# A change to a kernel

A Trainium2 kernel in Tile. Each change is traced through the code before it is run; then its result is given, and at the end why.

## The inputs

From the reference program:

~~~python
D_MODEL = 1024
BATCH = 1
SEQ = 1024
DEPTH = 1
RET_HEADS = 4
RET_DK = 256
RET_DV = 512
RET_CHUNK = 128
RET_QK_W = RET_HEADS * RET_DK
RET_V_W = RET_HEADS * RET_DV
ATT_GROUPS = ((128, 1), (512, 4), (2048, 16))
N_ATT_GROUPS = len(ATT_GROUPS)
ATT_HEADS_PER_GROUP = 4
ATT_HEAD_DIM = 128
ATT_GROUP_W = ATT_HEADS_PER_GROUP * ATT_HEAD_DIM
N_ATT_HEADS = N_ATT_GROUPS * ATT_HEADS_PER_GROUP
REL_BUCKETS = 32
REL_MAX_DIST = 2048
D_FF = 4 * D_MODEL
N_BRANCHES = 2
RMS_EPS = 1e-6
GN_EPS = 1e-5
ROPE_BASE = 10000.0
IN_SIZES = ([RET_QK_W, RET_QK_W, RET_V_W, RET_V_W]
            + [ATT_GROUP_W] * (3 * N_ATT_GROUPS)
            + [D_MODEL] * N_BRANCHES)
IN_COLS = sum(IN_SIZES)
IN_OFFSETS = [sum(IN_SIZES[:i + 1]) for i in range(len(IN_SIZES) - 1)]
kernel_name = "hybrid_retention_dilated_attn_block"
_drawn_inputs = setup_inputs
def setup_inputs(seed: int = 0) -> dict:
    key = jax.random.key(seed)
    ks = jax.random.split(key, 18)
    nrm = jax.random.normal
    f32 = jnp.float32
    return {
        "x": nrm(ks[0], (BATCH, SEQ, D_MODEL), f32),
        "c": nrm(ks[1], (BATCH, D_MODEL), f32),
        "w_ada": nrm(ks[2], (DEPTH, D_MODEL, 6 * D_MODEL), f32) * D_MODEL ** -0.5,
        "b_ada": nrm(ks[3], (DEPTH, 6 * D_MODEL), f32) * 0.02,
        "norm1_g": 1.0 + 0.02 * nrm(ks[4], (DEPTH, D_MODEL), f32),
        "w_in": nrm(ks[5], (DEPTH, D_MODEL, IN_COLS), f32) * D_MODEL ** -0.5,
        "rel_bias": nrm(ks[6], (REL_BUCKETS, N_ATT_HEADS), f32) * 0.5,
        "ret_gn_g": 1.0 + 0.02 * nrm(ks[7], (DEPTH, RET_V_W), f32),
        "ret_gn_b": 0.02 * nrm(ks[8], (DEPTH, RET_V_W), f32),
        "w_ret_out": nrm(ks[9], (DEPTH, RET_V_W, D_MODEL), f32) * RET_V_W ** -0.5,
        "w_att_out": nrm(ks[10], (DEPTH, ATT_GROUP_W, D_MODEL), f32) * ATT_GROUP_W ** -0.5,
        "w_o": nrm(ks[11], (DEPTH, D_MODEL, D_MODEL), f32) * D_MODEL ** -0.5,
        "norm2_g": 1.0 + 0.02 * nrm(ks[12], (DEPTH, D_MODEL), f32),
        "w_ff1": nrm(ks[13], (DEPTH, D_MODEL, D_FF), f32) * D_MODEL ** -0.5,
        "w_ff2": nrm(ks[14], (DEPTH, D_FF, D_MODEL), f32) * D_FF ** -0.5,
        "norm_f_g": 1.0 + 0.02 * nrm(ks[15], (D_MODEL,), f32),
    }
def setup_inputs(seed=0):
    import zlib
    import numpy as np
    out = dict(_drawn_inputs(seed))
    spreads = {}
    factors = {'norm1_g': 5.291,
     'ret_gn_g': 21.418,
     'ret_gn_b': 21.525,
     'norm2_g': 13.749,
     'norm_f_g': 21.063,
     'rel_bias': 14.762}
    for name, (base, spread) in spreads.items():
        noise = np.random.default_rng([zlib.crc32(name.encode()), seed]).standard_normal(out[name].shape)
        drawn = base * np.exp(spread * noise) if base else spread * noise
        out[name] = __import__('jax').numpy.asarray(drawn.astype(out[name].dtype))
    for name, factor in factors.items():
        out[name] = (out[name] * factor).astype(out[name].dtype)
    return out
~~~

## The kernel

This version passes the check below. Parts that the changes do not touch are left out, as marked.

~~~python
import itertools
import math
from contextlib import ExitStack
import numpy as np
import concourse.bass as bass
import concourse.tile as tile
from concourse import mybir
from concourse._compat import with_exitstack
F32 = mybir.dt.float32
F32R = mybir.dt.float32r
AF = mybir.ActivationFunctionType
ALU = mybir.AluOpType
# ... lines 13 to 15 left out
S = 1024
NK = D // P
H = 4
C = 128
NC = S // C
DV = 512
# ... lines 22 to 43 left out
class Steps:
# ... lines 45 to 50 left out
    def add(self, body, loads=(), manual=False):
        self.steps.append((list(loads), body, manual))
    def run(self, pre):
        nc = self.nc
        flat = [ld for loads, _, _ in self.steps for ld in loads]
        raws = {}
        state = {"issued": 0, "used": 0, "hold": len(flat)}
        def issue(hold=None):
            state["hold"] = hold or state["hold"]
            while state["issued"] < min(state["hold"], state["used"] + self.depth):
                i = state["issued"]
                raw = self.pool.tile([P, 1024], F32, tag="raw", name=f"raw{i}")
                src = flat[i][0]
# ... lines 64 to 69 left out
        def prepare(s, room, only=False):
# ... lines 71 to 73 left out
            while len(results[s]) < len(loads):
# ... lines 75 to 79 left out
                elif only:
# ... lines 81 to 83 left out
                results[s].append(prep(raws.pop(state["used"])))
                state["used"] += 1
                issue()
        pre(issue, lambda room: prepare(0, room), self.marks + [len(flat)])
        for s, (loads, body, manual) in enumerate(self.steps):
# ... lines 89 to 91 left out
            if manual:
# ... lines 93 to 106 left out
def block_kernel(ctx, tc, io, stop=None, dbg=None):
    nc = tc.nc
    ctx.enter_context(tc.manual_schedule())
    def fv(t):
        return t.bitcast(F32)
    dram = ctx.enter_context(tc.tile_pool(name="dram", bufs=1, space=bass.MemoryType.DRAM))
# ... lines 113 to 138 left out
    gnv = gnt[:, :32], gnt[:, 32:]
# ... lines 140 to 144 left out
    def split_w(raw):
        hi = whl.tile([P, 1024], F32R, tag="wh", name=raw.name + "h")
        lo = whl.tile([P, 1024], F32R, tag="wl", name=raw.name + "l")
        nc.scalar.copy(hi, raw)
# ... lines 149 to 151 left out
    def mm3(outs, w, xs, first, last, skip=False):
# ... lines 153 to 157 left out
        for o, (xh, xl) in zip(outs, xs):
            nc.tensor.matmul(o, wh, xh, start=False, stop=last, skip_group_check=skip)
# ... lines 160 to 164 left out
    class Blocks:
# ... lines 166 to 170 left out
        def prep(self, *items):
            for q, n in items:
# ... lines 173 to 184 left out
                kind = self.slots.pop(0)
                t = self.place(kind, f"{self.name}w{q}{n}")
                nc.scalar.copy(t[:, :512], src)
# ... lines 188 to 208 left out
        def post(self, q, n):
            a, d, b, c = self.ps[q]
            if n == "11":
                self.t[q] = self.temps(f"{self.name}t{q}")
                nc.scalar.copy(self.t[q][0], a)
# ... lines 214 to 219 left out
            elif n == "12":
                self.out(q, "11", a)
            elif n == "22":
                self.out(q, "21", c, u)
            elif n == "s4":
                self.out(q, "12", u, d)
        def run(self, items, sums, before=lambda q, n: None, after=lambda q, n: None, ahead=()):
            items_ahead = lambda i: i + 1 < len(items) and items[i + 1][1] in ahead
            for i, (q, n) in enumerate(items):
                before(q, n)
                self.mm(q, n)
                if n in ahead:
                    self.post(q, n)
                while sums and len(self.slots) > 1:
                    self.prep(sums.pop(0))
                if not items_ahead(i):
                    self.flush()
                if n not in ahead:
# ... lines 238 to 294 left out
    def startup(issue, prepare, limits):
# ... lines 296 to 301 left out
        xn = [x4(f"xn{b}") for b in range(NC)]
        for b in range(NC):
# ... lines 304 to 319 left out
        for b in range(NC):
# ... lines 321 to 333 left out
        first["lows"].pop(0)()
        mod1(1, (SH1,))
    def bias_rows(g):
# ... lines 337 to 339 left out
        nc.scalar.copy(r, ps)
# ... lines 341 to 355 left out
    def mod_load(i):
        return io["w_ada"][i], mod_prep(i)
    def h1_mods(k):
        sh = mods[:, SH1 + k:SH1 + k + 1]
        nc.vector.tensor_add(sh, sh, vec[:, VC_BADA + SH1 + k:VC_BADA + SH1 + k + 1])
        nc.vector.scalar_tensor_tensor(a1[:, k:k + 1], mods[:, SC1 + k:SC1 + k + 1], bs1[:, k:k + 1],
                                       vec[:, VC_N1 + k:VC_N1 + k + 1], op0=ALU.add, op1=ALU.mult)
    def h1_scale(k, j=None):
# ... lines 364 to 367 left out
        nc.scalar.activation(hh[k][:, ts], t, AF.Identity, bias=mods[:, SH1 + k:SH1 + k + 1])
# ... lines 369 to 396 left out
    R = {}
    def open_ret():
        x_ctx.close()
        R["p"] = ret_ctx.enter_context(tc.tile_pool(name="ret", bufs=1, reuse_waits="tile"))
        R["state"] = R["p"].tile([P, 2, DV], F32, name="state")
        R["sh"] = R["p"].tile([P, 2, DV], F32R, name="stateh")
        R["sl"] = R["p"].tile([P, 2, DV], F32R, name="statel")
    def etile(name, dt=F32):
        return R["p"].tile([P, 1024], dt, tag="E", bufs=11, name=name)
    y_d = dram.tile([P, 4, 8, 512], F32, name="y")
# ... lines 407 to 414 left out
    def copy_block():
        if copies:
            d, src, n, j = copies.pop(0)
            nc.sync.dma_start(d[n][j], io[src][WB[n], j])
            if n == "s3":
                quarter_sums(d, io[src], j)
    def quarter_sums(d, src, j):
        s1, s2, s3, s4 = (d[f"s{i}"][j] for i in (1, 2, 3, 4))
        def add(out, x):
            nc.gpsimd.dma_start(out, x, accum_op=ALU.add, max_dma_last_dim=8192)
        add(s1, src[3, j])
        add(s3, src[0, j])
        nc.gpsimd.dma_start(s2, s1)
        add(s2, src[0, j])
        nc.gpsimd.dma_start(s4, s2)
        add(s4, src[1, j])
    def dma_sum(out, x, y):
        flat = lambda t: t.rearrange("p a b -> p (a b)").rearrange("p (a b) -> p a b", b=2048)
        nc.gpsimd.dma_start(flat(out), flat(x))
        nc.gpsimd.dma_start(flat(out), flat(y), accum_op=ALU.add, max_dma_last_dim=8192)
    def gn_signs():
        for i, v in enumerate((VC_GNG, VC_GNB)):
            nc.vector.tensor_copy(gnv[i][:, :16], vec[:, v:v + 16])
            nc.vector.tensor_scalar_mul(gnv[i][:, 16:], vec[:, v:v + 16], -1.0)
    def result_sums():
        b11, b12, b21, b22 = (y_d[:, i] for i in range(4))
        dma_sum(yt_d["t1"], b11, b12)
        dma_sum(yt_d["t3"], b12, b22)
        dma_sum(yt_d["t2"], yt_d["t1"], b22)
        dma_sum(yt_d["t4"], yt_d["t2"], b21)
    hd = {}
    NG = H * NC
    qk_d = [dram.tile([P, 4, S], F32, name=f"qkd{h}") for h in range(H)]
    v_d = [dram.tile([P, NC, 2, DV], F32, name=f"vd{h}") for h in range(H)]
    def fetch(i):
        h, c = divmod(i, NC)
        if i > 1:
            hd["qk", i] = R["p"].tile([P, 4, C], F32, tag="qk", bufs=4, name=f"qk{h}{c}")
        elif i == 0:
            t = whl.tile([P, 1024], F32, tag="wl", name="qk01").rearrange("p (a b c) -> p a b c", a=2, b=4)
            for j in range(2):
                hd["qk", j] = t[:, j]
                nc.sync.dma_start(t[:, j], qk_d[0][:, :, j * C:(j + 1) * C])
        if i > 1:
            nc.sync.dma_start(hd["qk", i], qk_d[h][:, :, c * C:(c + 1) * C])
        if i > 0:
            v = R["p"].tile([P, 2, DV], F32R, tag="V", bufs=4, name=f"v{h}{c}")
        else:
            v = whl.tile([P, 1024], F32R, tag="wh", name="v00").rearrange("p (a b) -> p a b", a=2)
        hd["v", i] = v
        nc.sync.dma_start(fv(v), v_d[h][:, c])
    def flat(ps):
        return ps.rearrange("p a b -> p (a b)")
    def jit_qk(i):
        src = hd["qk", i]
        if i > 1:
            t = R["p"].tile([P, 2, 4, C], F32R, tag="j", bufs=3, name=f"j{i}")
        else:
            t = whl.tile([P, 1024], F32R, tag=("wh", "wl")[i], name=f"j{i}")
            t = t.rearrange("p (a b c) -> p a b c", a=2, b=4)
        nc.scalar.copy(t[:, 0], src)
        nc.gpsimd.tensor_sub(t[:, 1], src, fv(t[:, 0]))
        hd["j", i] = t
    def s_kt(i):
        p = R["p"]
        g = i
        h, c = divmod(g, NC)
        t = hd["j", g]
        ps = ps_s(f"sT{h}{c}")
        for i in range(2):
            nc.tensor.matmul(ps[:, :2 * C], t[:, 0, 2 + i, :], t[:, :, i, :], start=i == 0, stop=False,
                             skip_group_check=True)
            nc.tensor.matmul(ps[:, :C], t[:, 1, 2 + i, :], t[:, 0, i, :], start=False, stop=i == 1,
                             skip_group_check=True)
        pk = ps_s(f"kT{h}{c}", (P, 2, P)) if c < NC - 1 else None
        if pk is not None:
            for i in range(2):
                nc.tensor.transpose(pk[:, i, :], hd["qk", g][:, 2 + i], ident)
        sm = p.tile([P, C], F32, tag="sm", bufs=1, name=f"sm{h}{c}")
        smh = p.tile([P, C], F32R, tag="smh", bufs=2, name=f"smh{h}{c}")
        sml = p.tile([P, C], F32R, tag="sml", bufs=2, name=f"sml{h}{c}")
# ... lines 496 to 504 stand in the diff
            kl = p.tile([P, 2, P], F32R, tag="kl", bufs=1, name=f"kl{h}{c}")
# ... lines 506 to 511 stand in the diff
        if c == 0:
            hd["on", h] = [etile(f"on{h}{e}") for e in range(4)]
        for e in range(4):
# ... lines 515 to 531 stand in the diff
        nb = R["p"].tile([P, 1], F32, tag="nb", bufs=2, name=f"nb{h}{c}")
        nc.vector.scalar_tensor_tensor(nb, ba[:, 0:1], -1.0, gr, op0=ALU.mult, op1=ALU.mult)
        on = R["p"].tile([P, DV], F32, tag="on", bufs=2, name=f"onm{h}{c}")
        nc.scalar.activation(on, po, AF.Identity, scale=gr, bias=nb)
        hd["o", h, c] = on
    def chunk(h, c, ahead, w=None):
        p = R["p"]
        g = NC * h + c
        if g + 3 < NG:
            fetch(g + 3)
        if c % 4 == 0:
            hd["rgw"] = w
            hd["rgp"] = ps_mm(f"rg{h}{c}")
# ... lines 545 to 556 stand in the diff
            kh, kl = hd["k", g]
            kv = ps_mm(f"kv{h}{c}")
            for i in range(2):
# ... lines 560 to 577 stand in the diff
            for i in range(2):
                mm3([po], (t[:, 0, i, :], t[:, 1, i, :]), [(sh[:, i, :], sl[:, i, :])], i == 0, False)
# ... lines 580 to 586 stand in the diff
        ba = p.tile([P, 2], F32, tag="ba", bufs=2, name=f"ba{h}{c}")
        gr = p.tile([P, 1], F32, tag="gr", bufs=2, name=f"gr{h}{c}")
        nc.vector.bn_stats(bn, po)
        nc.vector.bn_aggr(ba, bn)
# ... lines 591 to 601 stand in the diff
    aq_d = {(p, g, a): dram.tile([P, S], F32, name=f"aqd{p}{g}{a}") for p in range(2) for g in range(3) for a in range(2)}
    h12_d = [dram.tile([P, 2, 512], F32, name=f"h12d{m}") for m in range(4)]
    av = {}
    def av_k(g, k, w):
        ws = slice((k % 2) * 512, (k % 2) * 512 + 512)
        if k == 0:
            av[g] = [ps_s(f"av{g}{c}") for c in range(NC)]
        if g == 0:
            parts = ((hh, 0), (hl, 0), (hh, 1)) if k == 0 else ((hh, 1), (hh, 0), (hl, 0))
            groups = (parts[:1], parts[1:2], parts[2:]) if k == 0 else (parts[:2], parts[2:])
        else:
            parts = ((hh, 1), (hh, 0), (hl, 0))
            groups = (parts,)
        for group in groups:
            for c in range(NC):
                for x, j in group:
                    nc.tensor.matmul(av[g][c], x[k][:, c * C:(c + 1) * C], w[j][:, ws], start=k == 0 and (x, j) == parts[0],
                                     stop=k == NK - 1 and (x, j) == parts[2], skip_group_check=True)
        for c in range(NC) if k == NK - 1 else ():
            if c % 2 == 0:
                t = x4(f"avo{g}{c}")
            o = t[:, DV * (c % 2):DV * (c % 2) + DV]
            nc.scalar.copy(o, av[g][c])
            nc.sync.dma_start(va_d[g][c * C:(c + 1) * C], o)
    def split_first(raw):
        hi = whl.tile([P, 1024], F32R, tag="wh", name=raw.name + "h")
        lo = whl.tile([P, 1024], F32R, tag="wl", name=raw.name + "l")
        nc.scalar.copy(hi, raw)
        first["lows"].append(lambda: nc.vector.tensor_sub(lo, raw, fv(hi)))
        return hi, lo
    split_first.weight = True
    def av_first(kk):
        def body(ahead, w):
            for k in (2 * kk, 2 * kk + 1):
                if k == 0:
                    for j, rb in enumerate(first["rb"]):
                        nc.scalar.copy(rb1[:, 512 * j:512 * j + 512], rb)
                if k % 2 == 0:
                    ahead(1)
                if k + 1 < NK:
                    h1_mods(k + 1)
                    h1_scale(k + 1)
                    if first["lows"]:
                        first["lows"].pop(0)()
                        h1_low(k + 1)
                        if k + 2 < NK:
                            mod1(k + 2)
                    elif k + 2 < NK:
                        mod1(k + 2, (SC1,))
                        h1_low(k + 1)
                        mod1(k + 2, (SH1,))
                    else:
                        h1_low(k + 1)
                if k in (6, 7):
                    avb_split(k - 6)
                av_k(0, k, w)
                if k == 3:
                    first["release"]()
                if k == 4:
                    for g in range(3):
                        nc.sync.dma_start(brow_d[g], bias_cut(rows, g)[:12])
                    avb_load(0)
                    avb_load(1)
                    for j in range(2):
                        avb_fetch(4, j)
                if k == 5:
                    for j in range(2):
                        avb_sum(j, "s1")
                    avb_load(2)
                    avb_load(3)
                if k == NK - 1:
                    for m in range(4):
                        nc.sync.dma_start(h12_d[m][:, 0], fv(hh[2 * m][:, 512:]))
                        nc.sync.dma_start(h12_d[m][:, 1], fv(hl[2 * m][:, 512:]))
                    sh = mods[:, SH1:SH1 + NK].rearrange("p (m j) -> p m j", j=2)
                    nc.vector.tensor_sub(dsh1, sh[:, :, 0], sh[:, :, 1])
        return body
    XA = {}
    for m in range(4):
        XA["11", m] = hh[2 * m][:, :512], hl[2 * m][:, :512]
# ... lines 682 to 684 left out
    def sums_of_h(name):
        low = None
        for m in range(4):
# ... lines 688 to 690 left out
            sh = mods[:, SH1 + k:SH1 + k + 1]
# ... lines 692 to 694 left out
            elif name == "t3":
                r = e1
                nc.vector.scalar_tensor_tensor(r, e1, dsh1[:, m:m + 1], o1, op0=ALU.add, op1=ALU.subtract)
            elif name == "t2":
                r = o1
                nc.vector.scalar_tensor_tensor(r, o1, sh, e0, op0=ALU.add, op1=ALU.add)
            else:
                r = o0
                nc.vector.scalar_tensor_tensor(r, o0, sh, o1, op0=ALU.add, op1=ALU.subtract)
# ... lines 704 to 709 left out
            nc.scalar.copy(hi, r)
# ... lines 711 to 740 left out
    def avb_split(m, j=None):
# ... lines 742 to 745 left out
        else:
            raw = AB.pop(("w", m) if j is None else ("w", m, j))
        hi, lo = avb_tile(n, "h", f"abh{n}"), avb_tile(n, "l", f"abl{n}")
        nc.scalar.activation(hi, raw, AF.Copy, scale=sign)
# ... lines 750 to 772 left out
    def avb_post(i, p):
# ... lines 774 to 778 left out
        if n in ("11", "s2"):
            nc.scalar.copy(r1, ps)
# ... lines 781 to 786 left out
        elif n == "s3":
            nc.vector.tensor_sub(r2, r2, ps)
        elif n == "22":
# ... lines 790 to 795 left out
    def av_blocks(ahead):
# ... lines 797 to 827 left out
    PAIRS = [{"r": r_pairs, "a": a_pairs, "g": g_pairs, "s": s_pairs}[i].pop(0) for i in "rsrarsrarsrarsraggagga"]
# ... lines 829 to 848 left out
    def a_out(q, n, x, y=None):
# ... lines 850 to 857 left out
        elif pair[0] == "a" and pair[1] == 2:
# ... lines 859 to 867 left out
        if n in ("12", "21"):
            if pair[0] == "g":
                dst = gate_d[GATES[2 * pair[1] + i]]
            elif pair[0] == "s":
                dst = srg_d[pair[1]][i]
            elif pair[0] == "a":
# ... lines 874 to 877 left out
    def rotate(q):
        _, t, h = PAIRS[q]
        u, v = BA.t[q]
        for hf in range(2):
            hs = slice(512 * hf, 512 * hf + 512)
# ... lines 883 to 891 left out
    gate_d = [dram.tile([P, S], F32, name=f"gated{i}") for i in range(16)]
    BA = Blocks("qa", XA, ["x"] * 4 + ["wh", "wl"] * 3, lambda kind: True, a_place, a_two, a_temps, a_out)
    def queries_keys(ahead):
# ... lines 895 to 898 left out
        while len(BA.slots) > 1:
            BA.prep(sums.pop(0))
# ... lines 901 to 905 left out
        def after(q, n):
# ... lines 907 to 912 left out
            if n == ORDER[-1] and PAIRS[q][0] == "r":
                while turns:
                    drain(turns.pop())
# ... lines 916 to 922 left out
        while turns:
            drain(turns.pop())
        values(ahead)
    VPLAN = {"11": ("11", 1, "a"), "12": ("21", 1, "b"), "s1": ("t1", 1, "c"), "s2": ("t2", -1, "a"),
             "s3": ("t3", -1, "a"), "22": ("t4", -1, "a"), "s4": ("22", 1, "c")}
    VSEQ = [(hp, n) for hp in range(2) for n in VPLAN]
    V = {"post": []}
    def v_place(i, part, j):
        name = f"vw{part}{i}{j}"
        return whl.tile([P, 1024], F32R, tag="w" + part, name=name) if i % 3 == 1 and i < 13 else x4(name, F32R)
    def v_load(i):
        hp, n = VSEQ[i]
        for j in range(2):
            lo = V["w", i, j] = v_place(i, "l", j)
            nc.sync.dma_start(fv(lo), wv_d[n][2 * hp + j])
    def v_w(i, j):
        lo, hi, sign = V["w", i, j], v_place(i, "h", j), float(VPLAN[VSEQ[i][1]][1])
        nc.scalar.activation(hi, fv(lo), AF.Copy, scale=sign)
        V["w", i, j] = hi, lo
        V["low", i, j] = lo, hi, sign
    def v_low(i, j):
        lo, hi, sign = V.pop(("low", i, j))
        if sign > 0:
            nc.vector.tensor_sub(lo, fv(lo), fv(hi))
        else:
            nc.vector.scalar_tensor_tensor(lo, fv(lo), -1.0, fv(hi), op0=ALU.mult, op1=ALU.subtract)
    def v_mm(i, p):
        hp, n = VSEQ[i]
        x, _, bank = VPLAN[n]
        new = n in ("11", "12", "s1")
        if new:
            V["ps", bank, p] = ps_s(f"v{bank}{hp}{p}")
        for m in range(4):
            xh, xl = (t[:, p * P:p * P + P] for t in XA[x, m])
            wh, wl = (t[:, 512 * (m % 2):512 * (m % 2) + 512] for t in V["w", i, m // 2])
            mm3([V["ps", bank, p]], (xh, xl), [(wh, wl)], new and m == 0, m == 3, True)
    def v_post(i, p):
        hp, n = VSEQ[i]
        ps = V["ps", VPLAN[n][2], p]
        if n == "11":
            V["r", p] = x4(f"vr{hp}{p}", F32R)
        r1, r2 = (fv(V["r", p])[:, 512 * j:512 * j + 512] for j in range(2))
        if n in ("11", "s2"):
            nc.scalar.copy(r1, ps)
            return
        if n == "s1":
            nc.scalar.mul(r2, ps, -1.0)
            return
        t = V["r", p].rearrange("p (a b) -> p a b", a=2)
        if n != "s4" and i > len(VSEQ) - 4:
            t = x4(f"vo{i}{p}", F32R).rearrange("p (a b) -> p a b", a=2)
        elif n != "s4":
            t = wraw.tile([P, 2, DV], F32R, tag="raw", name=f"vo{i}{p}")
        if n == "22":
            nc.scalar.mul(t[:, 0], ps, -1.0)
            nc.vector.scalar_tensor_tensor(t[:, 1], ps, -1.0, fv(t[:, 0]), op0=ALU.mult, op1=ALU.subtract)
        else:
            src, dst = {"12": (r1, r1), "s3": (r2, r2), "s4": (r1, r2)}[n]
            (nc.vector.tensor_sub if n == "s3" else nc.vector.tensor_add)(dst, src, ps)
            nc.scalar.copy(t[:, 0], dst)
            nc.vector.tensor_sub(t[:, 1], dst, fv(t[:, 0]))
        blk = {"12": "11", "s4": "12", "s3": "22", "22": "21"}[n]
        nc.sync.dma_start(v_d[2 * hp + int(blk[0]) - 1][:, p + 4 * (int(blk[1]) - 1)], fv(t))
    later_mods = [G1 + k for k in range(NK)] + [SH2 + k for k in range(NK)] + \
                 [SC2 + k for k in range(NK)] + [G2 + k for k in range(NK)]
    def v_mod(i):
        t, j = cs[:, i % 2], VMODS[i]
        nc.vector.scalar_tensor_tensor(t, t, 1.0, cb, op0=ALU.mult, op1=ALU.mult, accum_out=mods[:, j:j + 1])
        nc.vector.tensor_add(mods[:, j:j + 1], mods[:, j:j + 1], vec[:, VC_BADA + j:VC_BADA + j + 1])
    VMODS = [later_mods.pop(0) for _ in range(len(VSEQ) - 1)]
    def values(ahead):
        last = len(VSEQ) - 1
        for j in range(2):
            v_low(0, j)
        for i, (hp, n) in enumerate(VSEQ):
            if i + 2 <= last:
                v_load(i + 2)
            if i < last:
                nc.sync.dma_start(cs[:, i % 2], io["w_ada"][VMODS[i]])
            for p in range(4):
                v_mm(i, p)
                if V["post"]:
                    v_post(*V["post"].pop())
                V["post"].append((i, p))
                if p < 2 and i < last:
                    v_w(i + 1, p)
                    if p:
# ... lines 1010 to 1016 stand in the diff
                if i == last - 2 and p == 3:
                    first["release"]()
                if i == last - 1 and p in (1, 2):
                    jit_qk(p - 1)
                if i == last - 1 and p == 3:
                    ahead(2)
                if i == last and p == 0:
                    for m in range(4):
                        nc.gpsimd.dma_start(hh[2 * m][:, 512:], h12_d[m][:, 0])
                        nc.gpsimd.dma_start(hl[2 * m][:, 512:], h12_d[m][:, 1])
        v_post(*V["post"].pop())
        open_ret()
        for g in (1, 2):
            fetch(g)
        s_kt(0)
        banks(False)
    for kk in range(4):
        steps.add(av_first(kk), [(io["w_av"][kk], split_first)], manual=True)
    steps.mark()
    steps.add(av_blocks, manual=True)
    steps.add(queries_keys, manual=True)
    for h in range(H):
# ... lines 1039 to 1045 stand in the diff
    def open_att():
        ret_ctx.close()
        r0.close()
        A["r1"] = right_ctx.enter_context(tc.tile_pool(name="right1", bufs=1, side="right", reuse_waits="tile"))
        A["p"] = att_ctx.enter_context(tc.tile_pool(name="att", bufs=1, reuse_waits="tile"))
    def ring(name, dt=F32R):
        return A["p"].tile([P, 1024], dt, tag="ring", bufs=8, name=name)
    GW = (1920, 1536, 1024)
    def pslice(g, t, blk):
        if g == 0:
            return (t[:, 0:128], 1) if blk == 0 else (t[:, 128 + 256 * (blk - 1):128 + 256 * blk], 2)
        if g == 1:
            r, n = blk // 2, blk % 2
            return (t[:, 384 * r:384 * r + 128], 1) if n == 0 else (t[:, 384 * r + 128:384 * r + 384], 2)
        return t[:, 128 * blk:128 * (blk + 1)], 1
    def tok(g, blk):
        return slice(128 * blk, 128 * blk + 128)
    def keys(g, blk):
        if g == 0 and blk > 0 or g == 1 and blk % 2 == 1:
            return slice(128 * (blk - 1), 128 * (blk + 1))
        return tok(g, blk)
    def by_blocks(ps, g):
        v = flat(ps)
        if g == 1:
            return v.rearrange("p (n i r) -> p r n i", n=2, r=4)
        if g == 2:
            return v.rearrange("p (i r) -> p r i", r=8)
        return v
    def shaped(t, g):
        if g == 1:
            return t.rearrange("p (r n i) -> p r n i", r=4, n=2)
        if g == 2:
            return t.rearrange("p (r i) -> p r i", r=8)
        return t
    SB = {
        0: [[1, 2], [3, 4], [5, 6], [7, 0]],
        1: [[1, 3], [5, 7], [0, 2, 4, 6]],
        2: [[0, 1, 2, 3], [4, 5, 6, 7]],
    }
    def bias_load(pair):
        bt = A["p"].tile([P, 1280], F32, tag="bias", name=f"bias{pair}")
        A["bias"] = bt
        for g in range(3):
            for a in range(2):
                src = bias_d[g][2 * pair + a]
                if g < 2:
                    dst = bt[:, 512 * g + 256 * a:512 * g + 256 * a + 256]
                    off, w = 127, 256
                else:
                    dst = bt[:, 1024 + 128 * a:1024 + 128 * a + 128]
                    off, w = 255, 128
                ap = bass.AP(tensor=src.tensor, offset=src.offset + off, ap=[[383, 128], [1, w]])
                nc.sync.dma_start(dst, ap)
    def bias_of(g, a, full):
        bt = A["bias"]
        if g < 2:
            b = bt[:, 512 * g + 256 * a:512 * g + 256 * a + 256]
            return b if full else b[:, 128:256]
        return bt[:, 1024 + 128 * a:1024 + 128 * a + 128]
    def q_prep(pair, g, a):
        def prep(raw):
            hi, lo = ring(f"qh{pair}{g}{a}"), ring(f"ql{pair}{g}{a}")
            nc.scalar.mul(hi, raw, QSCALE)
            nc.vector.scalar_tensor_tensor(lo, raw, QSCALE, fv(hi), op0=ALU.mult, op1=ALU.subtract)
            A["q", g, a] = (hi, lo)
        return prep
    def k_split(pair, g, a, ps):
        hi, lo = ring(f"kh{pair}{g}{a}"), ring(f"kl{pair}{g}{a}")
        src, h_, l_ = by_blocks(ps, g), shaped(hi, g), shaped(lo, g)
        nc.scalar.copy(h_, src)
        nc.vector.tensor_sub(l_, src, fv(h_))
        A["k", g, a] = (hi, lo)
    def scores_gen(pair, g, a):
        p = A["p"]
        (qh, ql), (kh, kl) = A["q", g, a], A["k", g, a]
        t = p.tile([P, GW[g]], F32, tag=f"P{g}", bufs=2, name=f"P{pair}{g}{a}")
        A["P", g, a] = t
        for bank in SB[g]:
            ps = ps_s(f"sc{pair}{g}{a}{bank[0]}")
            col = 0
# ... lines 1126 to 1133 left out
            if all(x[1] == n for x in cols):
# ... lines 1135 to 1137 left out
                elif g == 1:
# ... lines 1139 to 1149 left out
    def scores_end(pair, g, a):
        p, t, st = A["p"], A["P", g, a], A["st"]
        if g == 0:
            nc.vector.reduce_max(st[:, g, 0:1, a], t[:, 0:128], axis=AX.X)
            nc.vector.reduce_max(st[:, g, 1:8, a], t[:, 128:].rearrange("p (b x) -> p b x", b=7), axis=AX.X)
        elif g == 1:
            tv = t.rearrange("p (r x) -> p r x", r=4)
            sv = st[:, g].rearrange("p (r n) x -> p r n x", n=2)
            nc.vector.reduce_max(sv[:, :, 0, a], tv[:, :, 0:128], axis=AX.X)
            nc.vector.reduce_max(sv[:, :, 1, a], tv[:, :, 128:384], axis=AX.X)
        else:
            nc.vector.reduce_max(st[:, g, :, a], t.rearrange("p (b x) -> p b x", b=8), axis=AX.X)
        ng = p.tile([P, 8], F32, tag="ng", bufs=2, name=f"ng{pair}{g}{a}")
        nc.vector.tensor_scalar_mul(ng, st[:, g, :, a], -1.0)
        for blk in range(8):
            v = pslice(g, t, blk)[0]
            nc.scalar.activation(v, v, AF.Exp, bias=ng[:, blk:blk + 1], accum_out=st[:, g, blk, 2 + a:3 + a])
    def v_rows(pair, g, j):
# ... lines 1168 to 1170 left out
        elif g == 1:
# ... lines 1172 to 1183 left out
    def v_split(pair, g):
        for j in range(2):
            lo = A["l", g, j]
            hi = v_tile(pair, g, j, "vh")
            nc.scalar.copy(hi, fv(lo))
# ... lines 1189 to 1195 left out
    def natural(t, g, x):
        if g == 0:
            ap = [[x, P], [P * x, 8], [1, x]]
        elif g == 1:
# ... lines 1200 to 1205 left out
    def stats_out(pair, g):
# ... lines 1207 to 1209 left out
        nc.sync.dma_start(natural(d, g, 4), blocks(A["st"][:, g], g))
        nc.sync.dma_start(A["stn"][:, g], natural(d, 0, 4))
    def weights(pair):
        p, st = A["p"], A["st"]
        stn = [st[:, 0], A["stn"][:, 1], A["stn"][:, 2]]
# ... lines 1215 to 1217 left out
        sm = p.tile([P, 8, 2], F32, tag="ssum", name=f"ssum{pair}")
# ... lines 1219 to 1226 left out
        nc.vector.tensor_add(sm, pr[:, 0], pr[:, 1])
        nc.vector.tensor_add(sm, sm, pr[:, 2])
        nc.vector.reciprocal(sm, sm)
        for g in range(3):
            nc.vector.tensor_mul(wt[:, g], wt[:, g], sm)
# ... lines 1232 to 1253 left out
    def pv_tr(pair, g, a, bank):
# ... lines 1255 to 1261 left out
        nc.scalar.copy(ph[:, :n], pt[:, :n])
# ... lines 1263 to 1282 left out
    def pv_end(pair, g, a, acc):
        f = flat(acc)
        sumt = A["P", 0, a][:, :1024]
        if g == 0:
            nc.scalar.copy(sumt, f)
# ... lines 1288 to 1291 left out
        if g == 2:
# ... lines 1293 to 1295 left out
            nc.scalar.copy(ah, sumt)
            nc.vector.tensor_sub(al, sumt, fv(ah))
            A["att", h] = (ah, al)
    def pv(pair, *groups):
# ... lines 1300 to 1310 left out
        for item in items:
# ... lines 1312 to 1315 left out
            if len(queue) == 3:
                yield mm(*queue.pop(0))
# ... lines 1318 to 1331 left out
    def att_step(pair, i):
        g, a = combos[i]
        def body(*args):
# ... lines 1335 to 1338 left out
            if i > 0:
                last = combos[i - 1]
                weave(gen, NK, scores_gen(pair, *last), len(SB[last[0]]), lag=2)
            elif pair == 0:
                args[0](1, True)
                normed(NG - 1)
                for _ in range(4):
                    next(gen)
                on_T(H - 1, NC - 2)
                on_T(H - 1, NC - 1)
                drain(gen)
                u_final(H - 1)
# ... lines 1351 to 1355 left out
            if i == 0:
                A["st"] = A["p"].tile([P, 3, 8, 4], F32, tag="st", name=f"st{pair}")
                bias_load(pair)
            k_split(pair, g, a, ps)
            if i > 0:
                scores_end(pair, *last)
                if last[1] == 1:
                    stats_out(pair, last[0])
        return body
    def cover_step(pair, n):
        i = COVER[pair][n]
        def body(*args):
# ... lines 1368 to 1377 left out
            elif n == 1:
                drain(at(gen, 4, lambda: v_split(pair, 0)))
            elif n == 2:
# ... lines 1381 to 1391 left out
            nc.scalar.activation(t, flat(ps), AF.Sigmoid)
            nc.sync.dma_start(gate_d[i], t)
        return body
    for pair in range(2):
        for i, (g, a) in enumerate(combos):
            steps.add(att_step(pair, i),
                      [wsplit(io["w_ak"][g * 4 + 2 * pair + a])] +
                      ([(aq_d[pair, *combos[i - 1]], q_prep(pair, *combos[i - 1]))] if i > 0 else []),
                      manual=i == pair == 0)
        for n in range(len(COVER[pair])):
            more = [(aq_d[pair, *combos[-1]], q_prep(pair, *combos[-1]))] if n == 0 else []
            steps.add(cover_step(pair, n), more + [wsplit(io["w_gate"][len(COVER[0]) * pair + n])], manual=n == 2)
# ... lines 1404 to 1406 left out
    def gate_step(w):
# ... lines 1408 to 1414 left out
        nc.scalar.activation(t, flat(ps), AF.Sigmoid)
# ... lines 1416 to 1423 left out
    def open_mh():
# ... lines 1425 to 1429 left out
        sh = mods[:, SH2:SH2 + NK].rearrange("p (m j) -> p m j", j=2)
        nc.vector.tensor_sub(dsh, sh[:, :, 0], sh[:, :, 1])
# ... lines 1432 to 1436 left out
    def att_out_step(j):
        def body(w):
# ... lines 1439 to 1454 left out
            for f in range(2):
# ... lines 1456 to 1458 left out
                nc.vector.tensor_mul(m, m, flat(ps))
# ... lines 1460 to 1463 left out
    Q = {"ps": {}, "post": [], "last": [], "todo": []}
    def r_x_load(i):
        n, c = RSEQ[i]
        b = RPLAN[n][0]
        src = y_d[:, YB.index(b)] if b in YB else yt_d[b]
# ... lines 1469 to 1471 left out
    def r_x(i, j):
        for m in (2 * j, 2 * j + 1):
            lo, hi, sign = Q["x", i, m], mh(f"rh{i}{m}"), float(RPLAN[RSEQ[i][0]][1])
            nc.scalar.activation(hi, fv(lo), AF.Copy, scale=sign)
            r_low(lo, hi, sign)
            Q["x", i, m] = hi, lo
    def r_low(*now):
        Q["last"].append(now)
        if len(Q["last"]) > 1 or not now:
            lo, hi, sign = Q["last"].pop(0)
# ... lines 1482 to 1485 left out
    def r_flush():
        while Q["last"]:
            lo, hi, sign = Q["last"].pop(0)
# ... lines 1489 to 1505 left out
    def r_w(i, s):
        lo, hi = Q["w", i, s], r_place(i, "h", s)
        nc.scalar.copy(hi, fv(lo))
# ... lines 1509 to 1520 left out
    def r_post(n, p):
# ... lines 1522 to 1532 left out
        if n in ("11", "s1", "s2"):
            nc.scalar.copy(dst, ps)
        else:
            (nc.vector.tensor_add if n == "12" else nc.vector.tensor_sub)(dst, dst, ps)
    def r_gate_load(blk):
        for j in range(2):
            t = G["mp"].tile([P, 2, 512], F32, tag="rl", bufs=2, name=f"ga{blk}{j}")
            for e in range(2):
                hf = int(blk[1]) - 1
                nc.sync.dma_start(t[:, e], gate_d[4 * j + 2 * e + int(blk[0]) - 1][:, 512 * hf:512 * hf + 512])
            Q["ga", blk, j] = t
    def r_final(blk, p):
        i, hf = 2 * p + int(blk[0]) - 1, int(blk[1]) - 1
        hs = slice(512 * hf, 512 * hf + 512)
# ... lines 1547 to 1554 left out
    def r_split(blk, p):
        i, hf = 2 * p + int(blk[0]) - 1, int(blk[1]) - 1
        m = G[1, i][:, 512 * hf:512 * hf + 512]
        if blk == "21":
            t = A["r1"].tile([P, S], F32R, tag="att", bufs=8, name=f"m{i}{hf}")
            hi, lo = t[:, :512], t[:, 512:]
        else:
            hi, lo = mh(f"mh{i}{hf}"), mh(f"ml{i}{hf}")
        nc.scalar.copy(hi, m)
        nc.vector.tensor_sub(lo, m, fv(hi))
        G["m", i, hf] = hi, lo
    DONE = {"s4": "12", "s3": "22", "12": "11"}
    def ret_out(ahead):
# ... lines 1568 to 1570 left out
        for i, (n, c) in enumerate(RSEQ):
# ... lines 1572 to 1578 left out
            for p in range(4):
                r_mm(i, p)
                if Q["post"]:
                    r_post(*Q["post"].pop())
# ... lines 1583 to 1586 left out
                elif p > 1 and i + 2 < len(RSEQ):
# ... lines 1588 to 1592 left out
                if i == len(RSEQ) - 1:
# ... lines 1594 to 1598 left out
                    if p == 1:
                        ahead(1)
# ... lines 1601 to 1608 left out
    steps.add(ret_out, manual=True)
# ... lines 1610 to 1623 left out
    def wo_step(hf, f):
        def body(w):
            if hf == 0 and f < 4:
                r_split("12", f)
                r_split("22", f)
            if hf == 0 and 0 < f < 5:
                w1_load((f - 1) % 2, 1 + (f - 1) // 2)
            if (hf, f) in EARLY:
                BF.prep(*EARLY[hf, f])
            if hf == 1 and f in (5, 6):
                w1_load(2, f - 4)
            hs = slice(512 * hf, 512 * hf + 512)
            ps = ps_s(f"wo{hf}{f}")
            ks = (0, 2, 4, 6, 1, 3, 5, 7)
            for k in ks:
                mm3([ps], wk(w, k), [G["m", k, hf]], k == 0, k == 7)
            if hf == 1 and f == 0:
                G["rs"] = rstd_rows(G["acc", "n20"], "n20", G["mp"])
            if hf == 1 and f == 1:
                G["rb"] = rstd_bcast(G["rs"], 0, 4, "n20")
            if hf == 1 and 1 < f < 7:
# ... lines 1645 to 1648 left out
            norm_acc(x, f, f"n2{hf}", G["mp"])
# ... lines 1650 to 1655 left out
    def h2_first(ks):
        def low():
            k, t, lo, hi = G.pop("h2low")
            nc.vector.scalar_tensor_tensor(lo, t, mods[:, SH2 + k:SH2 + k + 1], fv(hi), op0=ALU.add, op1=ALU.subtract)
        for k in ks:
# ... lines 1661 to 1663 left out
            nc.scalar.activation(hi, t, AF.Identity, bias=mods[:, SH2 + k:SH2 + k + 1])
# ... lines 1665 to 1670 left out
    for hf in range(2):
        for f in range(8):
            steps.add(wo_step(hf, f), [wsplit(io["w_o"][f])])
# ... lines 1674 to 1679 left out
    def w1_load(q, part):
        if q < 2:
            t = G["p"].tile([P, 1024], F32, tag="g1", bufs=8, name=f"w1r{q}{part}")
        elif q < 3:
# ... lines 1684 to 1698 left out
    def f_out(q, n, x, y=None):
# ... lines 1700 to 1709 left out
        if n in ("12", "21"):
# ... lines 1711 to 1713 left out
            elif i == 0:
# ... lines 1715 to 1717 left out
    def a_sums(q, part):
# ... lines 1719 to 1724 left out
        else:
            nc.vector.tensor_sub(r[:, 0], o[:, 512:], e[:, 512:])
            nc.vector.scalar_tensor_tensor(r[:, 1], M.pop(("t2", q)), -1.0, o[:, :512], op0=ALU.mult,
# ... lines 1728 to 1731 left out
    def x_split(name, m, src, pool, tag, bufs, k=None):
# ... lines 1733 to 1738 left out
        if k is None:
            nc.scalar.copy(hi, src)
            return lambda: nc.vector.tensor_sub(lo, src, fv(hi))
        sh = mods[:, SH2 + k:SH2 + k + 1]
        nc.scalar.activation(hi, src, AF.Identity, bias=sh)
        return lambda: nc.vector.scalar_tensor_tensor(lo, src, sh, fv(hi), op0=ALU.add, op1=ALU.subtract)
    def ff1(ahead):
# ... lines 1746 to 1860 left out
    def b_flush():
        if B["low"]:
            lo, src, hi = B["low"].pop()
            nc.vector.tensor_sub(lo, src, fv(hi))
    def b_split(hi, lo, src):
        nc.scalar.copy(hi, src)
# ... lines 1867 to 1886 left out
    def b_w(i, p):
# ... lines 1888 to 1895 left out
        elif n[0] == "s":
# ... lines 1897 to 1918 left out
    def second_ahead(n):
# ... lines 1920 to 1923 left out
        elif n == "s1":
# ... lines 1925 to 1928 left out
        elif n == "s3":
# ... lines 1930 to 1932 left out
        elif n == "12":
            for p in range(4):
                b_w(1, p)
        elif n == "22":
            b_load(1)
    def ff2_blocks(ahead):
        for i, (c, n) in enumerate(SEQ):
# ... lines 1940 to 1951 left out
            for p in range(4):
# ... lines 1953 to 1957 left out
                if B["post"]:
                    b_post(*B["post"].pop())
                B["post"].append((i, p))
                if i == len(SEQ) - 1 and p == 1:
                    b_flush()
                    ahead(1)
        b_flush()
        b_post(*B["post"].pop())
    def a_prep(t):
        def prep(raw):
            hi, lo = b_tiles(f"a{t}")
            nc.scalar.copy(hi, raw)
# ... lines 1970 to 1972 left out
    def ff2(c, j):
        def body(w):
            xs = [halves(*M["a", 4 * c + k]) for k in range(4)]
            for f in range(2):
                i = 2 * j + f
                ps = [ps_s(f"f2{c}{i}{hf}") for hf in range(2)]
                k4_mm(ps, w, f, xs)
                for hf in range(2):
                    x = G["x1", i][:, 512 * hf:512 * hf + 512]
                    nc.vector.scalar_tensor_tensor(x, ps[hf], mods[:, G2 + i:G2 + i + 1], x, op0=ALU.mult, op1=ALU.add)
# ... lines 1983 to 1985 left out
    def last_prep(j):
        def prep(raw):
            for f in range(2):
                src = raw[:, 512 * f:512 * f + 512]
                hi, lo = mh(f"wlh{j}{f}"), mh(f"wll{j}{f}")
                nc.scalar.copy(hi, src)
# ... lines 1992 to 2046 left out
    steps.add(ff1, manual=True)
    steps.add(ff2_blocks, manual=True)
# ... lines 2049 to 2122 left out
def pack(x, c, w_ada, b_ada, norm1_g, w_in, rel_bias, ret_gn_g, ret_gn_b,
         w_ret_out, w_att_out, w_o, norm2_g, w_ff1, w_ff2, norm_f_g):
    A = np.asarray
# ... lines 2126 to 2129 left out
    a = {
        "xT": np.ascontiguousarray(A(x)[0].T).reshape(NK, P, S),
        "c": A(c).reshape(1, D),
        "x": A(x)[0].reshape(NC, P, D),
# ... lines 2134 to 2172 left out
~~~

## The check

Each version is built for the chip and then run in the instruction-level simulator with its race detector on. The run must end, and the outputs must be finite and agree with the reference within bounds. A version can fail by a data race, a semaphore race, a deadlock, NaN or inf, wrong values, a read of memory that it has not written, or a refusal by the build. The simulator fills memory that was never written with NaN and refuses most reads of bytes that still belong to an earlier tile. Tile gives a tile its slot at its first write; tiles of one tag take their slots in the order in which the code first writes them, while other ready work may be reordered; a deadlock over slots is found when the kernel is built. The race detector takes semaphore waits and drains, with what follows from them, as order. Queue order serves between TensorE's matmuls and transposes, except in the row-tile case below; on another engine it does not order a compute instruction's write after an earlier compute instruction's read, whatever the distance. It also counts as data races, when nothing orders them, two engines on one PSUM bank and 32-partition quadrant, reads included; two matmuls from different row tiles of one tiling mode into one bank and quadrant; and two Pool instructions in which different Q7 cores both read or both write the same 16 partitions, the cores being counted from each operand's start partition. A wait on an engine's compute instruction covers its earlier compute instructions. Most reads of SBUF or PSUM bytes last written under another tensor's name are refused, padding included.

## Change 1, to the kernel above

~~~diff
--- before.py
+++ after.py
@@ -496,9 +496,6 @@
         nc.scalar.copy(sm, ps[:, :C])
         nc.vector.tensor_add(sm, sm, ps[:, C:2 * C])
         nc.vector.tensor_mul(sm, sm, decay[:, h * C:(h + 1) * C])
-        nc.scalar.copy(smh, sm)
-        nc.vector.tensor_sub(sml, sm, fv(smh))
-        hd["s", g] = (smh, sml)
         if pk is not None:
             kd = ct[:, CS_KDEC + h:CS_KDEC + h + 1]
             kh = p.tile([P, 2, P], F32R, tag="kh", bufs=1, name=f"kh{h}{c}")
@@ -506,6 +503,9 @@
             nc.scalar.mul(kh, pk, kd)
             nc.vector.scalar_tensor_tensor(flat(kl), flat(pk), kd, fv(flat(kh)), op0=ALU.mult, op1=ALU.subtract)
             hd["k", g] = (kh, kl)
+        nc.scalar.copy(smh, sm)
+        nc.vector.tensor_sub(sml, sm, fv(smh))
+        hd["s", g] = (smh, sml)
     def on_T(h, c):
         po = ps_s(f"oT{h}{c}", (P, 4, P))
         on = hd["o", h, c]
@@ -515,17 +515,21 @@
             nc.tensor.transpose(po[:, e, :], on[:, e * P:(e + 1) * P], ident)
         for e in range(4):
             nc.scalar.copy(hd["on", h][e][:, c * C:(c + 1) * C], po[:, e, :])
-    def u_final(h, es=range(4)):
-        for e in es:
-            i = h * 4 + e
-            t = hd["on", h][e]
-            for hf in range(2):
-                neg = 16 if hf == i % 2 else 0
-                b = t[:, 512 * hf:512 * hf + 512]
-                nc.scalar.activation(b, b, AF.Identity, scale=gnv[0][:, neg + i:neg + i + 1],
-                                     bias=gnv[1][:, neg + i:neg + i + 1])
-            nc.vector.tensor_mul(t, t, hd["srg", h, e])
-            nc.sync.dma_start(y_d[:, 2 * (i % 2):2 * (i % 2) + 2, i // 2], t.rearrange("p (t x) -> p t x", t=2))
+    def u_scaled(h, e):
+        i, t = h * 4 + e, hd["on", h][e]
+        for hf in range(2):
+            neg = 16 if hf == i % 2 else 0
+            b = t[:, 512 * hf:512 * hf + 512]
+            nc.scalar.activation(b, b, AF.Identity, scale=gnv[0][:, neg + i:neg + i + 1],
+                                 bias=gnv[1][:, neg + i:neg + i + 1])
+    def u_gated(h, e):
+        i, t = h * 4 + e, hd["on", h][e]
+        nc.vector.tensor_mul(t, t, hd["srg", h, e])
+        nc.sync.dma_start(y_d[:, 2 * (i % 2):2 * (i % 2) + 2, i // 2], t.rearrange("p (t x) -> p t x", t=2))
+    def u_final(h):
+        for e in range(4):
+            u_scaled(h, e)
+            u_gated(h, e)
     def normed(g):
         h, c = divmod(g, NC)
         po, ba, gr = hd["o", h, c]
@@ -545,12 +549,15 @@
         if c in (6, 7):
             hd["srg", h, c - 4] = etile(f"srg{h}{c - 4}")
             nc.sync.dma_start(hd["srg", h, c - 4], srg_d[h][c - 6])
-        if g + 2 < NG:
-            jit_qk(g + 2)
         ks = range(2 * (c % 4), 2 * (c % 4) + 2)
         late = int(c % 4 > 0)
+        gated = h > 0 and 1 < c < 6
         if g == 0:
             proj_mm(hd["rgp"], hd["rgw"], ks)
+        elif g + 2 < NG:
+            jit_qk(g + 2)
+        if gated:
+            u_scaled(h - 1, c - 2)
         vh, vl = hd["v", g][:, 0], hd["v", g][:, 1]
         st, sh, sl = R["state"], R["sh"], R["sl"]
         if c < NC - 1:
@@ -560,18 +567,19 @@
                 mm3([kv[:, i]], (kh[:, i, :], kl[:, i, :]), [(vh, vl)], True, True)
         if g > 0:
             proj_mm(hd["rgp"], hd["rgw"], ks[:late])
-        if g > 1:
-            on_T(*divmod(g - 2, NC))
         if c == 0:
             nc.vector.tensor_copy(flat(st), flat(kv))
         elif c < NC - 1:
             nc.vector.scalar_tensor_tensor(flat(st), flat(st), float(GAMMA[h] ** C), flat(kv),
                                            op0=ALU.mult, op1=ALU.add)
+        if g > 0:
+            normed(g - 1)
+        if gated:
+            u_gated(h - 1, c - 2)
+        if c % 4 < 3:
+            ahead(2)
         if g + 1 < NG:
             s_kt(g + 1)
-        if g > 0:
-            normed(g - 1)
-        ahead(2)
         po = ps_s(f"o{h}{c}")
         if c > 0:
             t = hd["j", g]
@@ -580,7 +588,8 @@
         mm3([po], hd["s", g], [(vh, vl)], c == 0, True)
         if c < NC - 1:
             nc.scalar.copy(flat(sh), flat(st))
-            nc.vector.tensor_sub(flat(sl), flat(st), fv(flat(sh)))
+        if g > 1:
+            on_T(*divmod(g - 2, NC))
         if g > 0:
             proj_mm(hd["rgp"], hd["rgw"], ks[late:])
         bn = p.tile([P, 6], F32, tag="bn", bufs=2, name=f"bn{h}{c}")
@@ -591,11 +600,14 @@
         nc.vector.tensor_add(gr, ba[:, 1:2], ct[:, CS_EPS + h:CS_EPS + h + 1])
         nc.gpsimd.tensor_tensor(gr, gr, mhalf[:, 0:1], op=ALU.pow)
         hd["o", h, c] = po, ba, gr
+        if c < NC - 1:
+            nc.vector.tensor_sub(flat(sl), flat(st), fv(flat(sh)))
         if c % 4 == 3:
             hd["srg", h, c // 4] = etile(f"srg{h}{c // 4}")
             nc.scalar.activation(hd["srg", h, c // 4], flat(hd["rgp"]), AF.Silu)
-        if h > 0 and 0 < c < 5:
-            u_final(h - 1, (c - 1,))
+            ahead(2)
+        if g == 0:
+            jit_qk(g + 2)
     def wsplit(ap):
         return ap, split_w
     va_d = [dram.tile([S, 512], F32, name=f"vad{g}") for g in range(3)]
@@ -1010,7 +1022,7 @@
                         v_low(i + 1, 0)
                 if p == 2 and i < last:
                     v_low(i + 1, 1)
-                if p == 3 and i > 0:
+                if p == (1 if i == last else 3) and i > 0:
                     v_mod(i - 1)
                 if i == last - 2 and p == 2:
                     fetch(0)
@@ -1039,7 +1051,7 @@
         for c in range(NC):
             steps.add((lambda h, c: lambda ahead, *w: chunk(h, c, ahead, *w))(h, c),
                       ([wsplit(io["w_rg"][2 * h + c // 4])] if c % 4 == 0 else []) +
-                      ([mod_load(later_mods.pop(0))] if c in ((1, 2, 3, 5, 6) if h < 3 else (1, 3, 5, 6)) else []), manual=True)
+                      ([mod_load(later_mods.pop(0))] if c in (1, 2, 7) or (c > 0 if h == 0 else c == 0) else []), manual=True)
     A = {}
     att_ctx = ExitStack()
     right_ctx = ExitStack()
~~~

### Trace

1. Hunks in order.
   - `s_kt`: the `smh`/`sml` split moves after the `kh`/`kl` split. Tags `sm`(1), `smh`/`sml`(2), `kh`/`kl`(1).
   - `u_final` is cut into `u_scaled` (ScalarE) and `u_gated` (VectorE plus store). Tag `E`(11), `y_d`.
   - `chunk`: `jit_qk(g + 2)` goes to the end when g = 0; `u_scaled(h-1, c-2)` and `u_gated(h-1, c-2)` run at c = 2..5 in place of `u_final(h-1, (c-1,))` at c = 1..4; `normed(g-1)` and `ahead(2)` go before `s_kt(g+1)`, `ahead` at c%4 == 3 to the end; `on_T(g-2)` goes after the `po` matmuls; the `sl` subtraction goes after the statistics. PSUM tiles of `ps_s` are touched.
   - `values`: the last `v_mod` runs at p = 1.
   - Steps: `mod_load` goes to other (h, c).

2. `s_kt`. Does anything read `hd["s", g]` between the old and the new place? Only `mm3([po], hd["s", g], ...)` in chunk g does, after `s_kt(g)` ended. With `pk` None (c = 7) the split still runs, since it stands outside the `if`. `sm` has one slot; `sm(g+1)` reuses it after both readers in `s_kt(g)`. `kh(g+1)` needs `kh(g)` released by `kv` of chunk g, which the code writes before `s_kt(g+1)`. Nothing waits forward.

3. `u_scaled` against the last transpose of the head. `on_T(h-1, 7)` has g-2 = 8(h-1)+7, so g = 8h+1: it runs in chunk (h,1), near the end. The first `u_scaled(h-1, 0)` is in chunk (h,2). Under the old start at c = 1 the new place of `u_scaled` would have preceded it; `1 < c < 6` closes that. c = 2,3,4,5 give e = 0,1,2,3, all four. `hd["srg", h-1, e]`: e = 0 from c = 3, e = 2,3 loaded at c = 6,7, e = 1 at c = 7. All are written before `u_gated`. Head 3 keeps `u_final(H - 1)`, whose single argument fits the new signature.

4. Slots of `E`: can `on_T(h, 0)` in chunk (h,2) wait on something later? Numbering by first write: head 0 has `on` 0..3, then srg0 = 4, srg2 = 5, srg3 = 6, srg1 = 7. Head 1's `on` are 8..11, srg0 = 12, srg2 = 13, srg3 = 14, srg1 = 15. With 11 slots tile 11 needs one that has been released: `u_gated(0,0)` of chunk (1,2) frees tile 0, `on[0][0]`, by its store, and tile 4, srg0. That line stands before `on_T(1,0)` now that `on_T` moved after `po`. Tile 12 at the end of (1,3) finds the one slot left over, and tile 1 is freed besides by `u_gated(0,1)` in (1,3). Before tiles 13 and 14, at c = 6 and 7, tiles 2 and 3 are freed too, at c = 4 and 5. At head 2's tiles 16..19 all of head 0's tiles are free; tile 8 is `on[1][0]`, freed in (2,2) before. Head 3 repeats this. By count the peak is 6 + 4 = 10 of 11. The slots suffice.

5. `on` tag, two slots. Now `normed(g-1)` precedes `on_T(g-2)`. Are three live? `on(g-1)` takes the slot of `on(g-3)`, whose reader `on_T(g-3)` ran in chunk g-1. Live are g-2 and g-1: two. `on_T(g-2)` reads `hd["o"]` as the normed tile, since `normed(g-2)` ran in chunk g-1.

6. PSUM `ps_s`: its buffer count is in left-out lines. A rotation of four tests the order. Old order per chunk: oT(g-2), sT, kT, `normed` frees o(g-1), o(g). New: `normed` frees o(g-1), then sT, kT, o(g), oT(g-2). Start: sT0 kT0 | sT1 kT1 o0 | sT2 kT2 o1 | sT3 kT3 o2 oT0. sT3 takes o0's place, freed by `normed(0)` in chunk 1; oT0 takes o1's, freed by `normed(1)` in chunk 2 before it. At the head's end: sT7 o6 oT4 | sT0 kT0 o7 oT5: o5 is freed early in chunk 6, before oT4, and o6 early in chunk 7, before o7. Freeing o earlier only relaxes demand. Bank conflicts between readers of `po` are ordered by Tile's tracked dependences.

7. `jit_qk`. For g = 0 it runs once, through the final `if`; the `elif` excludes it above. `hd["j", 2]` is first read by `s_kt(2)` in chunk 1. For g > 0 the `j` tag has three slots: j(g+2) is written beside j(g) and j(g+1), while j(g-1) was last read by `po` in chunk g-1 at the latest. `qk` 2 was fetched in `values` after `open_ret`.

8. State. `sh` is copied and `sl` subtracted after `po` of the same chunk; `st` is next changed in chunk g+1, after the `sl` line. The first read of the new `sl` is `po` of g+1. c = 7 skips both, and c = 0 reads neither. The Trainium skill's PSUM page has same-bank access by two engines as an error; `bn_stats` on `po` and the later `normed` activation both follow its matmuls by tracked dependences, and the `sl` line touches SBUF only.

9. `v_mod(12)` at i = 13, p = 1: `cs[:, 0]` was loaded at i = 12 and no load follows at i = last. `VMODS` has 13 entries, so index 12 exists. It reads written bytes.

10. `mod_load` count. Old: 5·3 + 4 = 19. New: h = 0 gives c = 1..7, that is 7; h = 1..3 give c = 0,1,2,7, that is 12. The total is 19, and 32 − 13 = 19, so `pop(0)` neither underruns nor leaves a column. All finish before `SH2`/`SC2`/`G2` are used.

11. Arity. Steps at c = 0 (h > 0) and (0,4) now carry both `wsplit` and `mod_load`, while `chunk(h, c, ahead, w=None)` takes one `w`. Does the body get two results? The collecting code is left out. `att_step` adds weight then `q_prep` (which returns None), `cover_step` adds `q_prep` then weight, both into `body(*args)`; that fits a runner which passes on only non-None results. `mod_prep` is not printed either, so this stays the open point.

12. `ahead` at c%4 == 3 now follows the last `proj_mm` and `Silu`, so the next `wh`/`wl` wait only on issued readers. At other c it precedes `s_kt(g+1)`, whose operands it does not supply. Stores and raw loads wait on earlier work.

13. Weighing: no certain fault appears. The riskiest new access is `on_T(h,0)` taking an `E` slot, closed by `u_gated(h - 1, c - 2)` standing before it in the same chunk. The double load of step 11 rests on unseen code. The forecast is a pass.

Verdict before the run: it passes the check (chance of passing: 84 in 100).

### Result

The version passed the check.

## Why change 1 passed

A near version read memory that it had not written, or went out of bounds:

~~~text
RuntimeError: Attempt to read data for sbuf tensor on00_5632 (id: 576) accessed memory that's potentially conflicting with
  - vwl130_5143 (line 255, id: 504)
~~~

From that version to this one:

~~~diff
--- before.py
+++ after.py
@@ -552,5 +552,5 @@
         ks = range(2 * (c % 4), 2 * (c % 4) + 2)
         late = int(c % 4 > 0)
-        gated = h > 0 and 0 < c < 5
+        gated = h > 0 and 1 < c < 6
         if g == 0:
             proj_mm(hd["rgp"], hd["rgw"], ks)
@@ -558,5 +558,5 @@
             jit_qk(g + 2)
         if gated:
-            u_scaled(h - 1, c - 1)
+            u_scaled(h - 1, c - 2)
         vh, vl = hd["v", g][:, 0], hd["v", g][:, 1]
         st, sh, sl = R["state"], R["sh"], R["sl"]
@@ -576,5 +576,5 @@
             normed(g - 1)
         if gated:
-            u_gated(h - 1, c - 1)
+            u_gated(h - 1, c - 2)
         if c % 4 < 3:
             ahead(2)
@@ -1052,5 +1052,5 @@
             steps.add((lambda h, c: lambda ahead, *w: chunk(h, c, ahead, *w))(h, c),
                       ([wsplit(io["w_rg"][2 * h + c // 4])] if c % 4 == 0 else []) +
-                      ([mod_load(later_mods.pop(0))] if c in (1, 6, 7) or (c > 0 if h == 0 else c == 0) else []), manual=True)
+                      ([mod_load(later_mods.pop(0))] if c in (1, 2, 7) or (c > 0 if h == 0 else c == 0) else []), manual=True)
     A = {}
     att_ctx = ExitStack()
~~~

The easiest place to break is the last transpose of a head against the scaling of that head. `on_T(h - 1, 7)` comes from `on_T(*divmod(g - 2, NC))`, so it runs at g = 8h + 1, chunk (h, 1). The change moved it after the `po` matmuls, while `u_scaled` stands near the head of the chunk. `u_scaled` reads both 512-column halves of `hd["on", h - 1][e]`, and columns 896 to 1023 are written only by that transpose's copies. The line `gated = h > 0 and 1 < c < 6` with `u_scaled(h - 1, c - 2)` puts the first scaling in chunk (h, 2), after it; c = 2..5 still covers e = 0..3.

The near version had `0 < c < 5` and `c - 1`. In chunk (1, 1) it scaled `on00` before `on_T(0, 7)`. The message names `on00` against `vwl130`, a value-weight tile from `v_load(13)`: the unwritten columns still held its bytes. The exact columns are inferred, as the message gives none. In the kernel before the change, `on_T` stood early in the chunk and `u_final(h - 1, (c - 1,))` at its end, so a start at c = 1 was safe. The deciding rule, that most reads of bytes still belonging to an earlier tile are refused, comes from the check and the message.

On a chip. No chip run of this version is shown, and a pass in the simulator leaves that open.

The trace in hindsight. The forecast was right. Step 3 decided it: it placed `on_T(h-1, 7)` at g = 8h + 1 and showed that a start at c = 1 would scale too early, which is the near version's fault. The recounts hold: 10 live `E` tiles of 11, 19 modulation loads, index 12 of 13 entries. Step 13 ranked the `E` slot as riskiest, although the near run broke at step 3's place. Step 6 rested on an assumed rotation of four and step 11 on unseen collecting code. The pass settles that `chunk`, with its single `w`, accepts steps carrying both loads, and that the unseen PSUM count suffices for this order.

To carry over. When a producer is moved later within a pipelined loop body and its consumer earlier, compute the trip in which the last slice is written, and check that the first full-width read falls after it.
